# A change to a kernel

A Trainium2 kernel in raw Bass. Each change is traced through the code before it is run; then its result is given, and at the end why.

## The inputs

From the reference program:

~~~python
D_MODEL = 1024
BATCH = 1
SEQ = 1024
DEPTH = 1
GRID_W = 64
CONV_W = 512
CONV_K = 3
N_HEADS = 8
HEAD_DIM = 64
ATTN_W = N_HEADS * HEAD_DIM
WIN_R = 8
WIN_C = 16
Q_ROWS = 8
Q_COLS = 16
K_COLS = 32
N_CBLK = GRID_W // Q_COLS
NEG_INF = -1e30
N_BRANCH = 2
PROJ_W = 3 * CONV_W + 3 * ATTN_W + N_BRANCH * D_MODEL
N_EXPERTS = 32
TOP_K = 4
D_EXPERT = D_MODEL
SWIGLU_ALPHA = 1.702
SWIGLU_LIMIT = 7.0
MOE_BLOCK = 128
NORM_EPS = 1e-6
kernel_name = "hybrid_shortconv_natten_moe_block"
_drawn_inputs = setup_inputs
def setup_inputs(seed: int = 0) -> dict:
    key = jax.random.key(seed)
    ks = jax.random.split(key, 20)
    f32 = jnp.float32
    nrm = lambda k, shape, scale: jax.random.normal(k, shape, f32) * scale
    L, D, E, F = DEPTH, D_MODEL, N_EXPERTS, D_EXPERT
    return {
        'x': nrm(ks[0], (BATCH, SEQ, D), 1.0),
        'norm_mix': 1.0 + nrm(ks[1], (L, D), 0.01),
        'w_in': nrm(ks[2], (L, D, PROJ_W), D ** -0.5),
        'conv_w': nrm(ks[3], (L, CONV_K, CONV_W), CONV_K ** -0.5),
        'w_out_conv': nrm(ks[4], (L, CONV_W, D), CONV_W ** -0.5),
        'q_norm': 1.0 + nrm(ks[5], (L, HEAD_DIM), 0.01),
        'k_norm': 1.0 + nrm(ks[6], (L, HEAD_DIM), 0.01),
        'rpb': nrm(ks[7], (L, N_HEADS, 2 * WIN_R - 1, 2 * WIN_C - 1), 0.02),
        'w_out_attn': nrm(ks[8], (L, ATTN_W, D), ATTN_W ** -0.5),
        'w_o': nrm(ks[9], (L, D, D), D ** -0.5),
        'norm_ffn': 1.0 + nrm(ks[10], (L, D), 0.01),
        'w_router': nrm(ks[11], (L, D, E), D ** -0.5),
        'b_router': nrm(ks[12], (L, E), 0.01),
        'w_gate': nrm(ks[13], (L, E, D, F), D ** -0.5),
        'b_gate': nrm(ks[14], (L, E, F), 0.01),
        'w_up': nrm(ks[15], (L, E, D, F), D ** -0.5),
        'b_up': nrm(ks[16], (L, E, F), 0.01),
        'w_down': nrm(ks[17], (L, E, F, D), F ** -0.5),
        'b_down': nrm(ks[18], (L, E, D), 0.01),
    }
def setup_inputs(seed=0):
    import zlib
    import numpy as np
    out = dict(_drawn_inputs(seed))
    spreads = {}
    factors = {'q_norm': 7.264,
     'k_norm': 8.0,
     'rpb': 17.458,
     'b_gate': 8.0,
     'b_up': 21.606,
     'b_down': 8.0}
    for name, (base, spread) in spreads.items():
        noise = np.random.default_rng([zlib.crc32(name.encode()), seed]).standard_normal(out[name].shape)
        drawn = base * np.exp(spread * noise) if base else spread * noise
        out[name] = __import__('jax').numpy.asarray(drawn.astype(out[name].dtype))
    for name, factor in factors.items():
        out[name] = (out[name] * factor).astype(out[name].dtype)
    return out
~~~

## The kernel

This version passes the check below. Parts that the changes do not touch are left out, as marked.

~~~python
from contextlib import ExitStack
import numpy as np
import concourse.bass as bass
from concourse import mybir
F32 = mybir.dt.float32
F32R = mybir.dt.float32r
BF16 = mybir.dt.bfloat16
I32 = mybir.dt.int32
U32 = mybir.dt.uint32
ALU = mybir.AluOpType
ACT = mybir.ActivationFunctionType
AX = mybir.AxisListType
P = 128
D = 1024
S = 1024
KT = D // P
TT = S // P
CONV = 512
HEADS, HD = 8, 64
GRID_W, ROWS = 64, S // 64
WIN_R, WIN_C = 8, 16
QR, QC = 8, 16
# ... lines 23 to 25 left out
COL_BASE = [0, 8, 24, 32]
COL_VAR = [0, 1, 1, 2]
BIG = 1e30
E, TOPK = 32, 4
SLOTS = 160
PICKS = 2 * P
MAX_PASSES = E + S * TOPK // SLOTS
NT = MAX_PASSES + 4
DUMMY = S
ROWS_OUT = S + 2 * P
EPS = 1e-6
LIMIT, ALPHA = 7.0, 1.702
GU_CHUNKS = 8
D_CHUNKS = 4
PASS_CHUNKS = GU_CHUNKS + D_CHUNKS
CH = 2048
# ... lines 42 to 46 left out
MSLOT = 4
WIN = 15 * 63 + 48
def layout(np_inputs):
    a = {k: np.asarray(v) for k, v in np_inputs.items()}
    cols = lambda v: np.ascontiguousarray(v.reshape(-1, P).T)
# ... lines 52 to 83 left out
def build(nc, A, out):
    ctx = ExitStack()
    with ctx:
        def sem(name):
            return ctx.enter_context(nc.semaphore(name))
        def sb(name, shape, dt=F32, where=ctx):
            return where.enter_context(nc.sbuf_tensor(name, shape, dt))
        psum = ctx.enter_context(nc.psum_tensor("psum", [P, 8 * 512], F32))
        bank = [psum[:, 512 * i:512 * i + 512] for i in range(8)]
        h2_rows = nc.dram_tensor("h2_rows", [ROWS_OUT, D], F32).ap()
# ... lines 94 to 103 stand in the diff
        zero_bf = sb("zero_bf", [P, 2], BF16)
        br_b = sb("br_b", [P, E])
        nffnc = sb("nffnc", [P, KT])
        wr = sb("wr", [P, KT, E])
        nmix = sb("nmix", [P, KT])
# ... lines 109 to 118 left out
        iota_bf = sb("iota_bf", [P, PICKS], BF16)
# ... lines 120 to 125 left out
        rows_bf = sb("rows_bf", [P, TT, E, 6], BF16)
        slot_of = sb("slot_of", [P, TT, E])
        table = sb("table", [1, 2 * NT + 1], I32)
# ... lines 129 to 205 left out
        pass_c = sb("pass_c", [P, 8], where=route)
        route.close()
        moe = ExitStack()
        xg = sb("xg", [P, D], where=moe)
        xgb = sb("xgb", [P, QD], where=moe)
        aT_hi = sb("aT_hi", [P, KT, P], F32R, where=moe)
        aT_lo = sb("aT_lo", [P, KT, P], F32R, where=moe)
        aTb = sb("aTb", [P, 2, P], where=moe)
        xTb = sb("xTb", [P, 2, P], where=moe)
        gtb = sb("gtb", [P, QD], where=moe)
        gt = sb("gt", [P, D], where=moe)
        ut = sb("ut", [P, D], where=moe)
        st = sb("st", [P, D], where=moe)
        xT_hi = sb("xT_hi", [P, KT, P], F32R, where=moe)
        xT_lo = sb("xT_lo", [P, KT, P], F32R, where=moe)
        utb = sb("utb", [P, QD], where=moe)
        stb = sb("stb", [P, QD], where=moe)
        ys = sb("ys", [P, D], where=moe)
        ysb = sb("ysb", [P, QD], where=moe)
        brow_gu = sb("brow_gu", [P, 2 * D], BF16, where=moe)
        brow_d = sb("brow_d", [P, D], BF16, where=moe)
        pick = sb("pick", [P, TT, PICKS], BF16, where=moe)
        slot_col = sb("slot_col", [P, TT, 1], where=moe)
        base = sb("base", [P, 1], where=moe)
        islot = sb("islot", [P, 12], where=moe)
        itmp = sb("itmp", [P, 4, 2], where=moe)
        gsum = sb("gsum", [P, 2], where=moe)
        idx_new = sb("idx_new", [P, 2], U32, where=moe)
        idx_cur = sb("idx_cur", [P, 2], U32, where=moe)
        gate_cur = sb("gate_cur", [P, 2], where=moe)
        rows_new = sb("rows_new", [P, 4], where=moe)
# ... lines 237 to 242 stand in the diff
        def front_tile(n):
            place = tiles_vk if n < 2 * TT else tiles_q
            return [place[:, n % 2, i, :].rearrange("p (k t) -> p k t", k=KT) for i in range(2)]
        def front_hi(it):
            return (hi_vq, hi_k, hi_vq)[it // 2][:, 2 * (it % 2):2 * (it % 2) + 2, :].rearrange("p a n -> p (a n)")
        def front_lo(it):
            return lo_v[:, 2 * it:2 * it + 2, :].rearrange("p a n -> p (a n)") if it < 2 else ring_lo[:, it % MSLOT, :]
# ... lines 250 to 255 left out
        consts_in = sem("consts_in"); masks_in = sem("masks_in")
        tile_hi = sem("tile_hi"); tile_lo = sem("tile_lo"); front_hi_ok = sem("front_hi_ok"); front_lo_ok = sem("front_lo_ok")
        made = sem("made")
        pool_c = sem("pool_c")
        zero_out = sem("zero_out")
        x_in = [sem(f"x_in{i}") for i in range(2)]
        w_in = [sem(f"w_in{i}") for i in range(MSLOT)]
        xsq = sem("xsq"); xvar = sem("xvar"); xrs = sem("xrs"); xnorm = sem("xnorm")
        xtr = sem("xtr"); xev = sem("xev")
        proj = sem("proj")
        qsq = sem("qsq"); qred = sem("qred"); qvar = sem("qvar"); qrs = sem("qrs"); qnorm = sem("qnorm"); qtr = sem("qtr"); qev = sem("qev")
        gain_ok = sem("gain_ok"); gain_in = sem("gain_in")
        vev = sem("vev"); v_moved = sem("v_moved")
        win_in = sem("win_in"); bias_ok = sem("bias_ok")
        sc = sem("sc"); smin = sem("smin"); sexp = sem("sexp"); sinv = sem("sinv"); snorm = sem("snorm")
        ptr = sem("ptr"); pev = sem("pev"); pvd = sem("pvd"); oev = sem("oev")
        uev = sem("uev"); cmul = sem("cmul"); cconv = sem("cconv"); bmul = sem("bmul")
        mtile = sem("mtile"); msig = sem("msig"); h_hi_ok = sem("h_hi_ok"); h_lo_ok = sem("h_lo_ok"); gate_hi_ok = sem("gate_hi_ok"); gate_lo_ok = sem("gate_lo_ok"); mmul = sem("mmul"); madd = sem("madd"); mhi = sem("mhi"); mixd = sem("mixd")
        yo_hi_ok = sem("yo_hi_ok"); yo_lo_ok = sem("yo_lo_ok"); merge_hi_ok = sem("merge_hi_ok"); merge_lo_ok = sem("merge_lo_ok"); wo_hi_ok = sem("wo_hi_ok"); wo_lo_ok = sem("wo_lo_ok")
        e_mm = sem("e_mm"); xe_in = [sem(f"xe_in{i}") for i in range(2)]; e_x1 = sem("e_x1"); e_sq = sem("e_sq"); e_var = sem("e_var"); e_rs = sem("e_rs")
        e_xn = sem("e_xn"); e_tr = sem("e_tr"); e_ht = sem("e_ht"); e_lg = sem("e_lg"); e_lc = sem("e_lc"); e_mx = sem("e_mx"); e_ix = sem("e_ix")
        x1_out = [sem(f"x1_out{i}") for i in range(2)]; h2_out = [sem(f"h2_out{i}") for i in range(2)]
# ... lines 278 to 283 stand in the diff
        g_atr = sem("g_atr"); g_ahi = sem("g_ahi"); g_alo = sem("g_alo"); g_d = sem("g_d"); g_y = sem("g_y")
        g_xtr = sem("g_xtr"); g_xhi = sem("g_xhi"); g_xlo = sem("g_xlo")
        g_base = sem("g_base"); g_col = sem("g_col"); g_pick = sem("g_pick"); g_imm = sem("g_imm"); g_ich = sem("g_ich"); g_rows = sem("g_rows")
        g_shift = sem("g_shift"); g_copy = sem("g_copy"); g_free = sem("g_free")
        g_gat = sem("g_gat"); g_gatb = sem("g_gatb"); g_sc = sem("g_sc"); g_scb = sem("g_scb")
        held = sem("held")
        items = []
        wk = A["w_in"].rearrange("(k p) n -> p k n", p=P)
        for c0 in (2560, 2048, 1536):
            for kh in range(2):
                items.append([(wk[:, 4 * kh:4 * kh + 4, c0:c0 + 512], 0, 4, 512)])
# ... lines 295 to 303 left out
        for k2 in range(4):
            items.append([(wo[:, 2 * k2:2 * k2 + 2, :], 0, 2, D)])
# ... lines 306 to 313 left out
        def wait_item(e, n):
            e.wait_ge(w_in[n % MSLOT], landed[n])
# ... lines 316 to 338 left out
        def hold(e, s, value):
            e.wait_ge(s, value)
            e.sem_inc(held, 1)
        block = ctx.enter_context(nc.Block())
        @block.sync
        def _(e):
            e.dma_start(xt[0], A["x"][0:P, :]).then_inc(x_in[0], 16)
            e.dma_start(xt[1], A["x"][P:2 * P, :]).then_inc(x_in[1], 16)
            for dst, src in ((nmix[:, :], A["nmix"]), (convw[:, :], A["convw"]),
                             (gain[:, :], A["qkgain"]), (br_b[:, :], A["b_r"].to_broadcast([P, E])), (nffnc[:, :], A["nffnc"]),
                             (wr[:, :, :], A["w_r"].rearrange("(k p) n -> p k n", p=P))):
                e.dma_start(dst, src).then_inc(consts_in, 16)
            def load_item(n):
                if n >= MSLOT:
                    wait_read(e, n - MSLOT)
                for src, off, k, w in items[n]:
                    e.dma_start(item_view(n, off, k, w), src).then_inc(w_in[n % MSLOT], 16)
# ... lines 356 to 365 left out
            for dst in (out, h2_rows):
                for r in (S, S + P):
                    e.dma_start(dst[r:r + P, :], zeros).then_inc(zero_out, 16)
# ... lines 369 to 391 left out
            def load_gate_up(p, c0, k, ex):
                _, slot, _, _ = chunk_at(p, c0)
                for j, w in enumerate((wg, wu)):
                    src = w[:, bass.ds(ex, 1), k:k + 1, :].rearrange("p e k n -> p (e k n)")
                    e.dma_start(ring[:, slot, D * j:D * j + D], src).then_inc(g_w[slot], 16)
            for t in range(TT):
                if t == 0:
                    e.wait_ge(oev, pairs)
                    e.wait_ge(mixd, 16)
                    e.dma_start(gain_row, A["nffn"].to_broadcast([P, D])).then_inc(gain_in, 16)
# ... lines 402 to 415 left out
            def load_down(p, c0, c, ex):
                _, slot, _, _ = chunk_at(p, c0)
                for j in range(2):
                    src = wd[:, bass.ds(ex, 1), 2 * c + j:2 * c + j + 1, :].rearrange("p e k n -> p (e k n)")
                    e.dma_start(ring[:, slot, D * j:D * j + D], src).then_inc(g_w[slot], 16)
# ... lines 421 to 426 left out
            def load_bias_d(ex):
                e.dma_start(brow_d[0:3, :], bias_parts[2, :, bass.ds(ex, 1), :].rearrange("i e n -> i (e n)")).then_inc(g_bd, 16)
                e.dma_start(brow_d[QT:QT + 3, 512:D], bias_parts[2, :, bass.ds(ex, 1), 512:D].rearrange("i e n -> i (e n)")).then_inc(g_bd, 16)
# ... lines 430 to 444 left out
            e.wait_ge(table_ok, 1)
# ... lines 446 to 475 left out
        def _(e):
            e.sem_inc(g_free, 1)
            e.memset(ident[:, :], 0.0).then_inc(pool_c, 1)
# ... lines 479 to 483 left out
            e.iota(iota_i[:, P:PICKS], pattern=[[0, 4], [1, QT]], base=P + 1, channel_multiplier=0).then_inc(pool_c, 1)
# ... lines 485 to 515 left out
            for hp in range(HEADS // 2):
# ... lines 517 to 521 left out
                for v in range(6):
                    rb, cv = v // 3, v % 3
                    r0, c0 = (4, 0)[rb], (16, 8, 0)[cv]
                    for i in range(2):
# ... lines 526 to 528 left out
                            e.wait_ge(smin, 2 * (8 * (hp - 1) + LAST_USE[v + 3]) + i + 1)
                        e.tensor_tensor(bias[:, 2 * (v % 3) + i, :].rearrange("p (r c) -> p r c", r=KR),
                                        masks[:, v, :].rearrange("p (r c) -> p r c", r=KR),
                                        win[:, i, r0:r0 + KR, c0:c0 + KC], ALU.subtract).then_inc(bias_ok, 1)
            for t in range(TT):
# ... lines 534 to 542 stand in the diff
            e.wait_ge(x1_out[0], 16 * TT // 2)
            e.wait_ge(x1_out[1], 16 * TT // 2)
            def pick_tokens(n, many=TT):
                hold(e, g_col, n)
                hold(e, g_imm, n)
                for t in range(many):
                    e.tensor_scalar(pick[:, t, :], iota_bf[:, :], slot_col[:, t, :], None, ALU.is_equal).then_inc(g_pick, 1)
# ... lines 550 to 570 left out
            e.wait_ge(table_ok, 1)
            n_loop = e.value_load(table[0:1, 2 * NT:2 * NT + 1], min_val=1, max_val=MAX_PASSES - 1)
            with e.Fori(0, n_loop) as p:
# ... lines 574 to 579 left out
                e.sem_inc(g_free, 1)
            for i in range(2):
                scatter(n_loop + i)
                scattered(n_loop + i)
                e.sem_inc(g_free, 1)
# ... lines 585 to 592 left out
        def _(e):
            e.sem_inc(g_warm, 1)
            e.sem_inc(g_y, 2)
# ... lines 596 to 602 left out
            def round_front(it):
# ... lines 604 to 606 left out
                e.activation(front_hi(it), ring[:, it % MSLOT, :], ACT.Copy).then_inc(front_hi_ok, 1)
# ... lines 608 to 623 left out
            def transposed(n):
# ... lines 625 to 629 left out
                else:
                    for i in range(2):
                        rb, r = (2 * t + i) // QR, (2 * t + i) % QR
                        dst = qkT[:, 4:8, 512 * rb:512 * rb + 512].rearrange("p h (b q) -> p h b q", b=4)[:, :, :, QC * r:QC * r + QC]
# ... lines 634 to 679 left out
            def round_gate_weights(n):
# ... lines 681 to 683 left out
                e.activation(gate_hi[:, n % 2, :], ring[:, (IT_MERGE + 2 * n) % MSLOT, :], ACT.Copy).then_inc(gate_hi_ok, 1)
            def round_merge_weights(n):
# ... lines 686 to 688 left out
                e.activation(merge_hi[:, :], ring[:, (IT_MERGE + 2 * n + 1) % MSLOT, 0:D], ACT.Copy).then_inc(merge_hi_ok, 1)
# ... lines 690 to 741 left out
            def gate_exp(t):
                e.wait_ge(f_nm, t + 1)
                e.activation(ev[:, t, :], top_v[:, t, 0:TOPK], ACT.Exp, bias=negmax[:, t:t + 1], scale=1.0,
                             accum_out=esum[:, t:t + 1]).then_inc(f_exp, 1)
            for t in range(TT):
                e.wait_ge(e_x1, 2 * t + 2)
# ... lines 748 to 756 stand in the diff
                    e.wait_ge(g_chunk, at - SPLIT + 1)
                e.wait_ge(g_w[slot], 32 * uses + 32)
                e.activation(w_hi[:, hs, :], ring[:, slot, :], ACT.Copy).then_inc(g_hi, 1)
            def round_rows(n, hi, small, at, at_b):
                e.wait_ge(g_xtr, n + 1)
                e.activation(small[:, :, :].rearrange("p i t -> p (i t)"), bank[at_b][:, 0:PICKS], ACT.Copy)
                for i in range(2):
                    e.activation(hi[:, 4 * i:4 * i + 4, :], bank[at + i][:, :].rearrange("p (k t) -> p k t", k=4), ACT.Copy).then_inc(g_xhi, 1)
# ... lines 765 to 769 left out
            def act_rows(n, hb, at, at_b, hi=aT_hi, small=aTb):
                hold(e, g_atr, n + 1)
                with e.If(hb > 0):
                    e.activation(small[:, :, :].rearrange("p i t -> p (i t)"), bank[at_b][:, 0:PICKS], ACT.Copy)
                for i in range(2):
                    e.activation(hi[:, 4 * i:4 * i + 4, :], bank[at + i][:, :].rearrange("p (k t) -> p k t", k=4), ACT.Copy).then_inc(g_ahi, 1)
            def y_out(n1, hb):
                e.wait_ge(g_free, n1 + 1)
                e.wait_ge(g_shift, n1 + 1)
                e.wait_ge(g_d, 2 * n1 + 1)
                e.activation(ys[:, 0:512], bank[4][:, :], ACT.Copy, scale=gate_cur[:, 0:1]).then_inc(g_y, 1)
                with e.If(hb > 0):
# ... lines 782 to 788 stand in the diff
                round_weights(0, k, True)
            e.activation(warm[:, :], half[:, 0:1], ACT.Sigmoid)
            for k in range(SPLIT, GU_CHUNKS):
                round_weights(0, k, False)
            round_weights(0, 8, False)
            round_rows(1, xT_hi, xTb, 4, 7)
            e.wait_ge(table_ok, 1)
            n_loop = e.value_load(table[0:1, 2 * NT:2 * NT + 1], min_val=1, max_val=MAX_PASSES - 1)
            hb0 = e.value_load(table[0:1, NT:NT + 1], min_val=0, max_val=1)
            round_weights(0, 8 + 1, False)
            sigmoid(0, hb0)
            with e.Fori(0, n_loop) as p:
                e.wait_ge(g_warm, 1 + p)
                e.activation(warm[:, :], half[:, 0:1], ACT.Sigmoid).then_inc(g_warm, 1)
                hb = e.value_load(table[0:1, bass.ds(p + NT, 1)], min_val=0, max_val=1)
                hbn = e.value_load(table[0:1, bass.ds(p + (NT + 1), 1)], min_val=0, max_val=1)
                round_weights(p, 8 + 2, False)
                with e.If(p > 0):
                    hbl = e.value_load(table[0:1, bass.ds(p + (NT - 1), 1)], min_val=0, max_val=1)
                    y_out(p, hbl)
                for k in range(3, 7):
                    round_weights(p, 8 + k, False)
# ... lines 811 to 845 left out
            e.activation(ys[:, 512:D], bank[6][:, :], ACT.Copy, scale=gate_cur[:, 0:1]).then_inc(g_y, 1)
        @block.vector
        def _(e):
            def x_norm(t):
                e.wait_ge(xsq, t + 1)
                e.tensor_scalar(var[:, t:t + 1], ss[:, t:t + 1], 1.0 / D, EPS, ALU.mult, ALU.add).then_inc(xvar, 1)
# ... lines 852 to 856 left out
            e.tensor_scalar(gain[:, 1:2], gain[:, 1:2], -float(HD) ** -0.5, None, ALU.mult).then_inc(gain_ok, 1)
# ... lines 858 to 863 left out
            e.sem_inc(g_shift, 1)
            def row_terms():
                e.wait_ge(made, 6)
                for i in range(3):
                    e.tensor_scalar(quarter[:, i:i + 1], dum[:, 0:1], float(DUMMY + QT * (i + 1)), None, ALU.is_ge).then_inc(rows_ok, 1)
# ... lines 869 to 876 left out
                e.scalar_tensor_tensor(out=row_base[:, 1:2], in0=quarter[:, 3:4], scalar=float(-QT), in1=dum[:, 0:1], op0=ALU.mult, op1=ALU.add).then_inc(rows_ok, 1)
                e.wait_ge(rows_ok, 8)
                e.tensor_scalar(row_base[:, 1:2], row_base[:, 1:2], float(P), 4.0, ALU.add, ALU.mult).then_inc(rows_ok, 1)
# ... lines 880 to 883 left out
                e.tensor_tensor(row_step[:, 1:2], quarter[:, 3:4], row_base[:, 1:2], ALU.subtract).then_inc(rows_ok, 1)
            def moe_bias(i):
# ... lines 886 to 888 left out
                elif i < 4:
                    e.wait_ge(bias_dv, 2 * i - 1)
                    e.tensor_tensor(bias_rest, bias_in if i == 1 else bias_rest, bias_bf[i - 1], ALU.subtract).then_inc(bias_dv, 1)
                    e.wait_ge(bias_dv, 2 * i)
                    e.tensor_copy(bias_bf[i], bias_rest).then_inc(bias_dv, 1)
            def rest_of_front(it):
                e.wait_ge(front_hi_ok, it + 1)
                e.tensor_tensor(front_lo(it), ring[:, it % MSLOT, :], front_hi(it).bitcast(F32), ALU.subtract).then_inc(front_lo_ok, 1)
            def rest_of_tile(n):
                t, (hi, lo) = n % TT, front_tile(n)
                e.wait_ge(tile_hi, n)
                e.tensor_tensor(lo, hT[:, :, P * t:P * t + P], hi.bitcast(F32), ALU.subtract).then_inc(tile_lo, 1)
# ... lines 901 to 950 left out
            def attn_out(n):
# ... lines 952 to 955 left out
                dst = oT[:, hp, :].rearrange("p (r c) -> p r c", c=GRID_W)
# ... lines 957 to 972 left out
            def conv_products(m0, m1):
                nonlocal taps
                for m in range(m0, m1):
                    j, part, hf = m // 6, (m % 6) // 2, m % 2
                    cols = slice(512 * hf, 512 * hf + 512)
                    if part == 1:
                        e.wait_ge(proj, 3 * TT + m + 1)
                        e.wait_ge(uev, 2 * j + hf + 1)
                        e.tensor_tensor(u[j % 2][:, cols], bank[m % 2][:, :], u[j % 2][:, cols], ALU.mult).then_inc(cmul, 1)
                    if part == 2:
# ... lines 983 to 985 left out
                        e.tensor_tensor(ypre[:, j, cols], bank[m % 2][:, :], ypre[:, j, cols], ALU.mult).then_inc(bmul, 1)
# ... lines 987 to 1005 left out
            def rest_of_gate_weights(n):
                e.wait_ge(gate_hi_ok, n + 1)
                s = (IT_MERGE + 2 * n) % MSLOT
                e.tensor_tensor(ring_lo[:, s, :], ring[:, s, :], gate_hi[:, n % 2, :].bitcast(F32), ALU.subtract).then_inc(gate_lo_ok, 1)
            def rest_of_merge_weights(n):
                e.wait_ge(merge_hi_ok, n + 1)
                s = (IT_MERGE + 2 * n + 1) % MSLOT
                e.tensor_tensor(ring_lo[:, s, 0:D], ring[:, s, 0:D], merge_hi[:, :].bitcast(F32), ALU.subtract).then_inc(merge_lo_ok, 1)
            def rest_of_rows_in(hf):
                if hf == 0:
                    e.wait_ge(proj, 3 * TT + 23)
                for k in range(KT):
                    e.wait_ge(h_hi_ok, 8 * hf + k + 1)
                    e.tensor_tensor(h_lo[hf][:, k, :], hT[:, k, HALF[hf]], h_hi[hf][:, k, :].bitcast(F32), ALU.subtract).then_inc(h_lo_ok, 1)
            def rest_of_branches(hf):
                for k in range(KT):
                    e.wait_ge(yo_hi_ok, 8 * hf + k + 1)
                    branch = (ypre, oT)[k // 4]
                    e.tensor_tensor(yo_lo[hf][:, k, :], branch[:, k % 4, HALF[hf]], yo_hi[hf][:, k, :].bitcast(F32), ALU.subtract).then_inc(yo_lo_ok, 1)
            def rest_of_out_weights(j):
                e.wait_ge(wo_hi_ok, j + 1)
                s = (IT_WO + j) % MSLOT
                if j < 2:
                    e.tensor_tensor(ring_lo[:, s, :], ring[:, s, :], gate_hi[:, j, :].bitcast(F32), ALU.subtract).then_inc(wo_lo_ok, 1)
                else:
                    e.tensor_tensor(ring_lo[:, s, :].rearrange("p (a n) -> p a n", a=4), ring[:, s, :].rearrange("p (a n) -> p a n", a=4),
                                    wo_hi_late[:, 4 * j - 8:4 * j - 4, :].bitcast(F32), ALU.subtract).then_inc(wo_lo_ok, 1)
# ... lines 1033 to 1037 left out
            for n in range(16):
# ... lines 1039 to 1055 left out
                e.tensor_tensor(mixed_lo[hf][:, d, :], tmp[2], mixed_hi[:, d, HALF[hf]].bitcast(F32), ALU.subtract).then_inc(mixd, 1)
# ... lines 1057 to 1070 left out
            def link(ins):
                chain[0] += 1
                ins.then_inc(f_dve, 1)
                e.wait_ge(f_dve, chain[0])
# ... lines 1075 to 1092 left out
            def gates_of(t):
                e.wait_ge(f_exp, t + 2)
                link(e.reciprocal(einv[:, t:t + 2], esum[:, t:t + 2]))
                link(e.tensor_tensor(gk[:, :, :], ev[:, t:t + 2, :], einv[:, t:t + 2, None].to_broadcast([P, 2, TOPK]), ALU.mult))
                link(e.tensor_tensor(ohg[:, :, :, :].rearrange("p t k e -> p (t k) e"), oh[:, t:t + 2, :, :].rearrange("p t k e -> p (t k) e"),
                                     gk[:, :, :].rearrange("p t k -> p (t k)")[:, :, None].to_broadcast([P, 2 * TOPK, E]), ALU.mult))
                link(e.tensor_reduce(gsm[:, 0, :, :], ohg[:, :, :, :].rearrange("p t k e -> p t e k"), AX.X, ALU.add))
                link(e.tensor_copy(rows_bf[:, t:t + 2, :, 3], gsm[:, 0, :, :]))
                link(e.tensor_tensor(gsm[:, 1, :, :], gsm[:, 0, :, :], rows_bf[:, t:t + 2, :, 3], ALU.subtract))
                link(e.tensor_copy(rows_bf[:, t:t + 2, :, 4], gsm[:, 1, :, :]))
                link(e.tensor_tensor(rows_bf[:, t:t + 2, :, 5], gsm[:, 1, :, :], rows_bf[:, t:t + 2, :, 4], ALU.subtract))
                e.sem_inc(f_gate, 1)
            e.wait_ge(made, 9)
            for t in range(TT):
# ... lines 1107 to 1117 left out
                e.tensor_scalar(var[:, t:t + 1], ss[:, t:t + 1], 1.0 / D, EPS, ALU.mult, ALU.add).then_inc(e_var, 1)
# ... lines 1119 to 1127 left out
                                       op0=ALU.mult, op1=ALU.mult).then_inc(e_xn, 1)
                if 0 < t < TT - 1:
                    logits_out(t - 1)
                    top(t - 1)
# ... lines 1132 to 1137 stand in the diff
            logits_out(TT - 1)
            top(TT - 1)
            routed(TT - 1)
            e.wait_ge(f_slot, 1)
            for t in range(3, TT - 1):
                e.tensor_scalar(pick[:, t, :], iota_bf[:, :], slot_col[:, t, :], None, ALU.is_equal).then_inc(g_pick, 1)
            e.wait_ge(f_pe, 2)
            link(e.tensor_tensor(count[:, :], bank[0][:, E:2 * E], pos[:, TT - 1, :], ALU.add))
            link(e.tensor_tensor(pos[:, TT - 1, :], bank[0][:, 0:E], pos[:, TT - 1, :], ALU.add))
            e.tensor_tensor(slot_col[:, TT - 1:, 0], pos[:, TT - 1:, 0], rt[:, TT - 1:, 0], ALU.mult).then_inc(f_slot, 1)
            e.wait_ge(f_slot, 2)
            e.tensor_scalar(pick[:, TT - 1, :], iota_bf[:, :], slot_col[:, TT - 1, :], None, ALU.is_equal).then_inc(g_pick, 1)
            e.tensor_scalar(first_b[:, :], count[0:1, 0:1], float(P), None, ALU.is_gt).then_inc(f_first, 1)
            def row_numbers(n, at):
                e.wait_ge(g_imm, n + 1)
                k = 4 * (n - 1)
                e.tensor_copy(islot[:, :], bank[at][:, 0:12]).then_inc(g_ich, 1)
                e.wait_ge(g_ich, k + 1)
                i6 = islot[:, :].rearrange("p (b c) -> p b c", b=2)
# ... lines 1157 to 1166 left out
                e.sem_inc(g_ich, 1)
            def rest_of_weights(p, c0):
                at, slot, hs, _ = chunk_at(p, c0)
                e.wait_ge(g_hi, at + 1)
                e.tensor_tensor(w_lo[:, hs, :], ring[:, slot, :], w_hi[:, hs, :].bitcast(F32), ALU.subtract).then_inc(g_lo, 1)
            def rest_of_rows(n, hi, lo, at):
                e.wait_ge(g_xhi, 2 * n + 2)
                for i in range(2):
                    e.tensor_tensor(lo[:, 4 * i:4 * i + 4, :], bank[at + i][:, :].rearrange("p (k t) -> p k t", k=4),
                                    hi[:, 4 * i:4 * i + 4, :].bitcast(F32), ALU.subtract).then_inc(g_xlo, 1)
            def slots_of(n, ex):
                e.tensor_scalar(base[:, :], base[:, :], float(-SLOTS), None, ALU.add).then_inc(g_base, 1)
# ... lines 1179 to 1181 left out
            def evacuate(n, hb):
# ... lines 1183 to 1186 left out
                e.tensor_scalar(gt[:, :], psum[:, 0:D], LIMIT, None, ALU.min).then_inc(g_ev, 1)
                e.wait_ge(g_gu, 2 * n + 2)
                e.tensor_scalar(ut[:, :], psum[:, D:2 * D], LIMIT, -LIMIT, ALU.min, ALU.max).then_inc(g_ev, 1)
# ... lines 1190 to 1198 left out
            def rest_of_act(n, at, hi=aT_hi, lo=aT_lo):
                e.wait_ge(g_ahi, 2 * n + 2)
                for i in range(2):
                    e.tensor_tensor(lo[:, 4 * i:4 * i + 4, :], bank[at + i][:, :].rearrange("p (k t) -> p k t", k=4),
                                    hi[:, 4 * i:4 * i + 4, :].bitcast(F32), ALU.subtract).then_inc(g_alo, 1)
            def shift_rows(n, last):
                e.wait_ge(g_free, n + 2)
                e.wait_ge(g_copy, 2 * n + 2)
                e.tensor_copy(idx_cur[:, :], rows_cur[:, 0:2])
                e.tensor_copy(gate_cur[:, :], rows_cur[:, 2:4]).then_inc(g_shift, 1)
                if not last:
                    e.wait_ge(g_shift, n + 2)
                    e.tensor_copy(rows_cur[:, :], rows_next[:, :]).then_inc(g_copy, 1)
                    e.wait_ge(g_copy, 2 * n + 3)
                    e.wait_ge(g_rows, n + 3)
                    e.tensor_copy(rows_next[:, :], rows_new[:, :]).then_inc(g_copy, 1)
            link(e.memset(npass[:, :], 1.0))
            for i in range(1, -(-S // SLOTS)):
                link(e.scalar_tensor_tensor(out=npass[:, :], in0=count[:, :], scalar=float(SLOTS * i), in1=npass[:, :], op0=ALU.is_gt, op1=ALU.add))
            def first_numbers():
                e.wait_ge(f_num, 1)
                link(e.tensor_copy(islot[:, 0:6], bank[6][:, 0:6]))
                i3 = islot[:, 0:6].rearrange("p (b c) -> p b c", b=2)
                e.tensor_tensor(itmp[:, 0, :], i3[:, :, 0], i3[:, :, 1], ALU.add)
                link(e.tensor_tensor(itmp[:, 1, :], i3[:, :, 2], row_step[:, :], ALU.mult))
                e.tensor_tensor(itmp[:, 2, :], itmp[:, 0, :], unit_row[:, :], ALU.mult)
                link(e.tensor_tensor(itmp[:, 3, :], itmp[:, 1, :], row_base[:, :], ALU.add))
                e.tensor_tensor(rows_cur[:, 0:2], itmp[:, 2, :], itmp[:, 3, :], ALU.add)
                e.tensor_tensor(idx_new[:, :], itmp[:, 2, :], itmp[:, 3, :], ALU.add).then_inc(g_rows, 1)
            def first_gates():
                e.wait_ge(g_imm, 1)
                link(e.tensor_copy(islot[:, 6:12], bank[6][:, 8:14]))
                i3 = islot[:, 6:12].rearrange("p (b c) -> p b c", b=2)
# ... lines 1232 to 1241 stand in the diff
            for d in (1, 2, 4, 8, 16):
                link(e.tensor_tensor(scan[:, 1 - cur, 16:], scan[:, cur, 16:], scan[:, cur, 16 - d:16 + E - d], ALU.add))
                cur = 1 - cur
            pinc = scan[:, cur, 16:]
            link(e.tensor_tensor(pexc[:, :], pinc, npass[:, :], ALU.subtract))
            link(e.tensor_scalar(pexc[:, :], pexc[:, :], float(SLOTS), None, ALU.mult))
            pid, expert, left, has_b = (pass_c[:, i:i + 1] for i in range(4))
            link(e.tensor_scalar(pid, dum[:, 0:1], float(-DUMMY), None, ALU.add))
            link(e.tensor_scalar(pass_e[:, 0, :], pinc, pid, None, ALU.is_le))
            link(e.tensor_reduce(expert, pass_e[:, 0, :], AX.X, ALU.add))
            link(e.tensor_scalar(pass_e[:, 1, :], iota_f[:, 0:E], expert, None, ALU.is_equal))
            link(e.tensor_tensor(pass_e[:, 2, :], count[:, :], pexc[:, :], ALU.add))
            link(e.tensor_tensor(pass_e[:, 3, :], pass_e[:, 1, :], pass_e[:, 2, :], ALU.mult))
# ... lines 1255 to 1271 stand in the diff
                    e.tensor_scalar(pick[:, t, :], iota_bf[:, :], slot_col[:, t, :], None, ALU.is_equal).then_inc(g_pick, 1)
# ... lines 1273 to 1283 stand in the diff
            for k in range(5, GU_CHUNKS):
                rest_of_weights(0, k)
            n_loop = e.value_load(table[0:1, 2 * NT:2 * NT + 1], min_val=1, max_val=MAX_PASSES - 1)
            hb0 = e.value_load(table[0:1, NT:NT + 1], min_val=0, max_val=1)
            rest_of_weights(0, 8)
            rest_of_rows(1, xT_hi, xT_lo, 4)
            evacuate(0, hb0)
            row_numbers(2, 7)
            with e.Fori(0, n_loop) as p:
                hb = e.value_load(table[0:1, bass.ds(p + NT, 1)], min_val=0, max_val=1)
                hbn = e.value_load(table[0:1, bass.ds(p + (NT + 1), 1)], min_val=0, max_val=1)
                exn = e.value_load(table[0:1, bass.ds(p + 3, 1)], min_val=0, max_val=E - 1)
                for k in range(1, 4):
                    rest_of_weights(p, 8 + k)
                swiglu(p, hb)
                rest_of_weights(p, 8 + 4)
                slots_of(p + 3, exn)
                for k in range(5, 7):
                    rest_of_weights(p, 8 + k)
                rest_of_act(p, 4)
                for k in range(7, GU_CHUNKS):
                    rest_of_weights(p, 8 + k)
# ... lines 1306 to 1335 left out
        def _(e):
            e.sem_inc(g_d, 2)
# ... lines 1338 to 1354 left out
            for g in range(3):
                for t in range(TT):
# ... lines 1357 to 1366 left out
                    for k in range(KT):
# ... lines 1368 to 1372 left out
                        else:
                            if k % 4 == 0:
                                e.wait_ge(front_lo_ok, it + 1)
                            hi, lo = front_tile(n)
# ... lines 1377 to 1491 left out
            def router(t):
# ... lines 1493 to 1495 left out
                dst = bank[6][:, E * (t % 2):E * (t % 2) + E]
# ... lines 1497 to 1515 left out
            def out_products(t, i, ks):
                for k in ks:
# ... lines 1518 to 1523 left out
                    dst, hi = bank[2 * (t % 2) + i][:, :], mixed_hi[:, k, P * t:P * t + P]
# ... lines 1525 to 1544 left out
                    if i == 0:
                        h2_transpose(t - 1)
                router(t - 1)
                positions(t - 2)
            h2_transpose(TT - 1)
# ... lines 1550 to 1569 stand in the diff
                e.wait_ge(g_rows, n)
                for b in range(2):
                    for t in range(TT):
                        ins = e.matmul(bank[at][:, 6 * b:6 * b + 6], pick[:, t, P * b:P * b + P],
                                       rows_bf[:, t, bass.ds(ex, 1), :].rearrange("p e c -> p (e c)"), start=(t == 0), stop=(t == TT - 1))
                ins.then_inc(g_imm, 1)
            def rows_transpose(n, at, at_b):
# ... lines 1577 to 1580 left out
                for k in range(KT):
                    e.transpose(bank[at + k // 4][:, P * (k % 4):P * (k % 4) + P], xg[:, P * k:P * k + P], ident[:, :])
                for i in range(2):
                    ins = e.transpose(bank[at_b][:, P * i:P * i + P], xgb[:, P * i:P * i + P], ident[:, :])
                ins.then_inc(g_xtr, 1)
            def product(dst, hi, lo, w_up, w_rest, start, stop):
                e.matmul(dst, hi, w_up, start=start, stop=False)
                e.matmul(dst, hi, w_rest, start=False, stop=False)
                return e.matmul(dst, lo, w_up, start=False, stop=stop)
            def gate_up(p, c0, k, extra, b, hi=xT_hi, lo=xT_lo, small=xTb, halves=False, aside=None):
                at, _, hs, _ = chunk_at(p, c0)
                e.wait_ge(g_hi, at + 1)
                for i in range(4):
                    if halves and i == 2:
                        e.wait_ge(g_ev, 2 * p + 2)
                    if hi is aT_hi and k == 0 and i == 3:
                        e.wait_ge(table_ok, 1)
                    e.matmul(bank[i][:, :], hi[:, k, :], w_hi[:, hs, 512 * i:512 * i + 512], start=(k == 0), stop=False)
                for i in range(4):
                    e.matmul(bank[i][:, :], lo[:, k, :], w_hi[:, hs, 512 * i:512 * i + 512], start=False, stop=False)
                if aside:
                    aside()
                if extra:
                    with e.If(b > 0):
                        for kb in extra:
                            pair = ring[:, (c0 + kb - k) % NSLOT, :].rearrange("p (g n) -> p g n", g=2)
# ... lines 1607 to 1612 stand in the diff
                ins.then_inc(g_chunk, 1)
            def gate_up_bias(n, b):
                hold(e, g_bgu, 64 * n + 64)
                with e.If(b > 0):
                    for j in range(4):
# ... lines 1618 to 1623 left out
            def act_transpose(n, hb, at, at_b):
                e.wait_ge(g_act, n + 1)
                hold(e, g_y, 2 * n + 2)
                with e.If(hb > 0):
                    for i in range(2):
                        e.transpose(bank[at_b][:, P * i:P * i + P], utb[:, P * i:P * i + P], ident[:, :])
                for k in range(KT):
                    ins = e.transpose(bank[at + k // 4][:, P * (k % 4):P * (k % 4) + P], ut[:, P * k:P * k + P], ident[:, :])
                ins.then_inc(g_atr, 1)
            def down(p, c0, c, b, aside=None):
                at, slot, hs, _ = chunk_at(p, c0)
                e.wait_ge(g_hi, at + 1)
# ... lines 1636 to 1641 left out
                halves = [(k, h, D * (k % 2) + 512 * h) for k in (2 * c, 2 * c + 1) for h in range(2)]
                for k, h, at0 in halves:
                    e.matmul(bank[4 + h][:, :], aT_hi[:, k, :], w_hi[:, hs, at0:at0 + 512], start=(k == 0), stop=False)
                for k, h, at0 in halves:
                    e.matmul(bank[4 + h][:, :], aT_lo[:, k, :], w_hi[:, hs, at0:at0 + 512], start=False, stop=False)
                if aside:
                    aside()
                e.wait_ge(g_lo, at + 1)
                for k, h, at0 in halves:
                    ins = e.matmul(bank[4 + h][:, :], aT_hi[:, k, :], w_lo[:, hs, at0:at0 + 512], start=False, stop=False)
# ... lines 1652 to 1658 left out
                    e.matmul(bank[4 + h][:, :], ones_bf[QT * h:QT * h + 3, :], brow_d[QT * h:QT * h + 3, 512 * h:512 * h + 512], start=False, stop=True).then_inc(g_d, 1)
            def extra_of(k):
                return (k - 1, k) if k % 2 else ()
            e.wait_ge(f_first, 1)
# ... lines 1663 to 1675 stand in the diff
                        rows_transpose(1, 4, 7)
                gate_up_bias(0, b)
            first_gate_up(hb0)
            n_loop = e.value_load(table[0:1, 2 * NT:2 * NT + 1], min_val=1, max_val=MAX_PASSES - 1)
            ex2 = e.value_load(table[0:1, 2:3], min_val=0, max_val=E - 1)
            e.wait_ge(g_xhi, 4)
            slot_rows(2, ex2, 7)
            with e.Fori(0, n_loop) as p:
# ... lines 1684 to 1686 left out
                def load_flags():
                    flags["hbn"] = e.value_load(table[0:1, bass.ds(p + (NT + 1), 1)], min_val=0, max_val=1)
                    flags["hb"] = e.value_load(table[0:1, bass.ds(p + NT, 1)], min_val=0, max_val=1)
                    hold(e, g_rows, p + 3)
                def third_expert():
                    flags["ex3"] = e.value_load(table[0:1, bass.ds(p + 3, 1)], min_val=0, max_val=E - 1)
                gate_up(p, 8, 0, (), None, halves=True, aside=load_flags)
                hbn, hb = flags["hbn"], flags["hb"]
                for k in range(1, 4):
                    gate_up(p, 8 + k, k, extra_of(k), hbn)
# ... lines 1697 to 1728 left out
            def last_down(b):
                def part(c, h, small):
                    at, slot, hs, _ = chunk_at(n_loop, 20 + c)
                    if h == 0:
                        e.wait_ge(g_lo, at + 1)
# ... lines 1734 to 1786 left out
~~~

## The check

Each version is built for the chip and then run in the instruction-level simulator with its race detector on. The run must end, and the outputs must be finite and agree with the reference within bounds. A version can fail by a data race, a semaphore race, a deadlock, NaN or inf, wrong values, a read of memory that it has not written, or a refusal by the build. The simulator fills memory that was never written with NaN and refuses most reads of bytes that still belong to an earlier tile.

## Change 1, to the kernel above

~~~diff
--- before.py
+++ after.py
@@ -94,10 +94,12 @@
         bias_parts = nc.dram_tensor("bias_parts", [3, 3, E, D], BF16).ap()
         h2_quarters = h2_rows.rearrange("r (j c) -> (r j) c", j=4)
         out_quarters = out.rearrange("r (j c) -> (r j) c", j=4)
+        sb("ring_pad", [P, 72])
         parts = ExitStack()
         ring_lo = sb("ring_lo", [P, NSLOT, CH], F32R, where=parts)
         parts.close()
         ring = sb("ring", [P, NSLOT, CH])
+        sb("ring_end", [P, 56])
         ident = sb("ident", [P, P])
         ones_bf = sb("ones_bf", [P, P], BF16)
         tri_bf = sb("tri_bf", [P, P], BF16)
@@ -237,6 +239,7 @@
         rows_next = sb("rows_next", [P, 4], where=moe)
         rows_cur = sb("rows_cur", [P, 4], where=moe)
         warm = sb("warm", [P, 1], where=moe)
+        sb("w_pad", [P, 152], where=moe)
         w_hi = sb("w_hi", [P, SPLIT, CH], F32R, where=moe)
         w_lo = sb("w_lo", [P, SPLIT, CH], F32R, where=moe)
         moe.close()
@@ -278,6 +281,7 @@
         f_dve = sem("f_dve"); f_nm = sem("f_nm"); f_exp = sem("f_exp"); f_pe = sem("f_pe"); f_bf = sem("f_bf"); f_gate = sem("f_gate"); f_slot = sem("f_slot"); f_col = sem("f_col"); f_row = sem("f_row"); table_ok = sem("table_ok"); f_first = sem("f_first"); f_num = sem("f_num")
         bias_ld = sem("bias_ld"); bias_dv = sem("bias_dv"); bias_st = sem("bias_st"); rows_ok = sem("rows_ok")
         g_w = [sem(f"g_w{i}") for i in range(NSLOT)]
+        first_lo = sem("first_lo")
         g_warm = sem("g_warm"); g_hi = sem("g_hi"); g_lo = sem("g_lo"); g_chunk = sem("g_chunk")
         g_bgu = sem("g_bgu"); g_bd = sem("g_bd")
         g_gu = sem("g_gu"); g_ev = sem("g_ev"); g_sig = sem("g_sig"); g_mul = sem("g_mul"); g_act = sem("g_act")
@@ -534,9 +538,15 @@
                 e.wait_ge(e_var, t + 1)
                 e.tensor_tensor(rstd[:, t:t + 1], var[:, t:t + 1], half[:, 0:1], ALU.pow).then_inc(e_rs, 1)
             e.memset(ysb[:, :], 0.0).then_inc(made, 1)
+            def first_rest(h):
+                e.wait_ge(g_hi, 1)
+                cols = slice(D * h, D * h + D)
+                e.tensor_tensor(w_lo[:, 0, cols], ring[:, 0, cols], w_hi[:, 0, cols].bitcast(F32), ALU.subtract).then_inc(first_lo, 1)
+            first_rest(0)
             e.wait_ge(f_slot, 1)
             for t in range(3):
                 e.tensor_scalar(pick[:, t, :], iota_bf[:, :], slot_col[:, t, :], None, ALU.is_equal).then_inc(g_pick, 1)
+            first_rest(1)
             e.wait_ge(h2_out[0], 16 * TT // 2)
             e.wait_ge(h2_out[1], 16 * TT // 2)
             e.wait_ge(zero_out, 64)
@@ -748,9 +758,8 @@
                 if t:
                     e.wait_ge(e_sq, t)
                 e.activation(junk_e, xe[t % 2], ACT.Square, accum_out=ss[:, t:t + 1]).then_inc(e_sq, 1)
-                if t:
+                if 0 < t < TT - 1:
                     gate_exp(t - 1)
-            gate_exp(TT - 1)
             def round_weights(p, c0, fresh):
                 at, slot, hs, uses = chunk_at(p, c0)
                 if not fresh:
@@ -782,7 +791,11 @@
                     e.activation(ysb[:, :], bank[7][:, 0:QD], ACT.Copy, scale=gate_cur[:, 1:2])
                 e.wait_ge(g_d, 2 * n1 + 2)
                 e.activation(ys[:, 512:D], bank[5][:, :], ACT.Copy, scale=gate_cur[:, 0:1]).then_inc(g_y, 1)
-            for k in range(MSLOT):
+            round_weights(0, 0, True)
+            gate_exp(TT - 2)
+            round_weights(0, 1, True)
+            gate_exp(TT - 1)
+            for k in range(2, MSLOT):
                 round_weights(0, k, True)
             round_rows(0, aT_hi, aTb, 4, 7)
             for k in range(MSLOT, SPLIT):
@@ -1132,6 +1145,8 @@
                     routed(t - 1)
                 if t in (3, 5):
                     gates_of(t - 3)
+                if t == TT - 2:
+                    gates_of(TT - 4)
             e.wait_ge(f_pe, 1)
             link(e.tensor_copy(pos[:, :, :], bank[7][:, 0:TT * E].rearrange("p (t e) -> p t e", t=TT)))
             e.tensor_tensor(slot_col[:, 0:TT - 1, 0], pos[:, 0:TT - 1, 0], rt[:, 0:TT - 1, 0], ALU.mult).then_inc(f_slot, 1)
@@ -1232,10 +1247,7 @@
                 link(e.tensor_tensor(gsum[:, :], i3[:, :, 0], i3[:, :, 1], ALU.add))
                 e.tensor_tensor(rows_cur[:, 2:4], gsum[:, :], i3[:, :, 2], ALU.add).then_inc(g_copy, 1)
             first_numbers()
-            gates_of(TT - 4)
-            gates_of(TT - 2)
-            rest_of_weights(0, 0)
-            first_gates()
+            e.sem_inc(g_lo, 1)
             link(e.memset(scan[:, :, :], 0.0))
             link(e.tensor_copy(scan[:, 0, 16:], npass[:, :]))
             cur = 0
@@ -1255,17 +1267,17 @@
             link(e.tensor_reduce(left, pass_e[:, 3, :], AX.X, ALU.add))
             link(e.scalar_tensor_tensor(out=left, in0=pid, scalar=float(-SLOTS), in1=left, op0=ALU.mult, op1=ALU.add))
             e.tensor_scalar(has_b, left, float(P), None, ALU.is_gt).then_inc(f_col, 1)
-            rest_of_rows(0, aT_hi, aT_lo, 4)
+            gates_of(TT - 2)
             e.wait_ge(f_row, 2)
             link(e.tensor_scalar(table[:, 0:NT], bank[3][0:1, 0:NT], float(E - 1), None, ALU.min))
             link(e.tensor_copy(table[:, NT:2 * NT], bank[3][0:1, P:P + NT]))
             link(e.tensor_scalar(table[:, 2 * NT:], pinc[0:1, E - 1:E], -2.0, None, ALU.add))
             e.sem_inc(table_ok, 1)
             e.memset(base[:, :], 0.0)
-            rest_of_weights(0, 1)
             link(e.tensor_tensor(rt2[:, :, :], pos[:, :, :], pexc[:, None, :].to_broadcast([P, TT, E]), ALU.add))
             link(e.tensor_tensor(slot_of[:, :, :], rt2[:, :, :], rt[:, :, :], ALU.mult))
-            rest_of_weights(0, 2)
+            first_gates()
+            rest_of_rows(0, aT_hi, aT_lo, 4)
             def first_picks(n, ts):
                 e.wait_ge(g_col, n)
                 for t in ts:
@@ -1273,11 +1285,12 @@
             ex1 = e.value_load(table[0:1, 1:2], min_val=0, max_val=E - 1)
             slots_of(1, ex1)
             first_picks(1, range(TT))
-            rest_of_weights(0, 3)
+            rest_of_weights(0, 1)
             row_numbers(1, 7)
             e.wait_ge(g_rows, 2)
             e.tensor_copy(rows_next[:, :], rows_new[:, :]).then_inc(g_copy, 1)
-            rest_of_weights(0, 4)
+            for k in range(2, 5):
+                rest_of_weights(0, k)
             ex2 = e.value_load(table[0:1, 2:3], min_val=0, max_val=E - 1)
             slots_of(2, ex2)
             first_picks(2, range(4, TT))
@@ -1550,20 +1563,19 @@
             router(TT - 1)
             positions(TT - 2)
             last_positions()
-            def first_sums(c0, at):
+            def first_sums(c0, dst):
                 for b in range(2):
                     for t in range(TT):
-                        ins = e.matmul(bank[6][:, at + 3 * b:at + 3 * b + 3], pick[:, t, P * b:P * b + P], rows_bf[:, t, 0, c0:c0 + 3],
+                        ins = e.matmul(dst[:, 3 * b:3 * b + 3], pick[:, t, P * b:P * b + P], rows_bf[:, t, 0, c0:c0 + 3],
                                        start=(t == 0), stop=(t == TT - 1))
                 return ins
             e.wait_ge(g_pick, TT)
-            first_sums(0, 0).then_inc(f_num, 1)
-            e.wait_ge(f_gate, TT // 2)
-            first_sums(3, 8).then_inc(g_imm, 1)
+            first_sums(0, bank[6][:, 0:6]).then_inc(f_num, 1)
             def pass_rows():
                 e.wait_ge(f_col, 1)
                 e.matmul(bank[3][0:1, 0:P], pass_c[:, 1:2], ident[:, :], start=True, stop=True).then_inc(f_row, 1)
                 e.matmul(bank[3][0:1, P:2 * P], pass_c[:, 3:4], ident[:, :], start=True, stop=True).then_inc(f_row, 1)
+            pass_rows()
             gu_bias = brow_gu[0:3, :].rearrange("i (j n) -> i j n", j=2)
             def slot_rows(n, ex, at):
                 e.wait_ge(g_pick, TT * n + TT)
@@ -1607,6 +1619,8 @@
                             for j in range(4):
                                 e.matmul(bank[6][QT * j:QT * j + QT, :].rearrange("p (g n) -> p g n", g=2), small[:, kb % 2, QT * (kb // 2):QT * (kb // 2) + QT],
                                          pair[:, :, QD * j:QD * j + QD], start=(kb == 0), stop=False)
+                if hi is aT_hi and k == 0:
+                    e.wait_ge(first_lo, 2)
                 e.wait_ge(g_lo, at + 1)
                 for i in range(4):
                     ins = e.matmul(bank[i][:, :], hi[:, k, :], w_lo[:, hs, 512 * i:512 * i + 512], start=False, stop=False)
@@ -1663,13 +1677,15 @@
             hb0 = e.value_load(first_b[0:1, 0:1], min_val=0, max_val=1)
             def first_gate_up(b):
                 rows_transpose(0, 4, 7)
-                pass_rows()
-                e.wait_ge(g_copy, 1)
+                e.wait_ge(f_gate, TT // 2)
+                first_sums(3, bank[6][:, 8:14]).then_inc(g_imm, 1)
+                def gates_read():
+                    e.wait_ge(g_copy, 1)
                 for k in range(GU_CHUNKS):
                     if k % 4 == 0:
                         e.wait_ge(g_xlo, 1 + k // 4)
-                    gate_up(0, k, k, (k,), b, aT_hi, aT_lo, aTb)
-                    if k == 2:
+                    gate_up(0, k, k, (k,), b, aT_hi, aT_lo, aTb, aside=None if k else gates_read)
+                    if k == 0:
                         ex1 = e.value_load(table[0:1, 1:2], min_val=0, max_val=E - 1)
                         slot_rows(1, ex1, 7)
                     if k == 6:
~~~

### Trace

1. The hunks in order.
- SBUF: unnamed pads `ring_pad` (72), `ring_end` (56), `w_pad` (152 fp32 columns); addresses shift.
- New semaphore `first_lo`.
- GpSimd: `first_rest(0)` and `first_rest(1)` write `w_lo[:, 0, cols]` from `ring[:, 0]` and `w_hi[:, 0]`.
- ScalarE: `gate_exp(6)` and `gate_exp(7)` move behind `round_weights(0, 0)` and `round_weights(0, 1)`.
- VectorE: `gates_of(4)` moves into the loop at t = 6; `rest_of_weights(0, 0)` becomes `e.sem_inc(g_lo, 1)`; `gates_of(6)`, `first_gates`, `rest_of_rows(0, ...)` and `rest_of_weights(0, 1..3)` move later.
- TensorE: `pass_rows()` moves earlier; the second `first_sums` (`bank[6][:, 8:14]`, `g_imm`) moves into `first_gate_up`; `g_copy >= 1` becomes an aside of chunk 0; new wait `first_lo >= 2`; `slot_rows(1, ex1, 7)` moves from k = 2 to k = 0.

2. Space and operands. The pads add (72 + 56 + 152) × 4 = 1120 bytes per partition; the total cannot be formed. Offsets stay multiples of 4 bytes. The GpSimd `tensor_tensor` has three SBUF operands of [128, 1024], so the bar on PSUM is respected. Its output is F32R; the Trainium skill does not say whether GpSimd may write that type.

3. `first_rest`. It waits `g_hi >= 1`, raised by ScalarE's copy `ring[:, slot, :]` to `w_hi[:, hs, :]`, itself behind `g_w[slot]`. The two halves cover columns 0–1023 and 1024–2047, all of CH = 2048. TensorE reads `w_lo[:, 0]` after `first_lo >= 2`, which needs both increments. With `hs = 0` for chunk 0 the read is ordered; `chunk_at` is left out. Reuse of slot 0 goes through `g_chunk`, raised after that matmul.

4. Can `round_weights(0, 0)` block the gates? It now precedes `gate_exp(6)` and needs `g_w[0] >= 32`. It follows the square of t = 7. `gates_of(4)` at t = 6 needs `f_exp >= 6`, that is `gate_exp(5)`, issued at ScalarE's t = 6, which needs `f_nm >= 6` from `top(5)`, run on VectorE in the same trip just before. No cycle forms there. The waits before the load of chunk 0 are left out.

5. `g_lo`. Values: 1 from the bare increment, 2 to 5 from chunks 1 to 4, 6 to 8 from chunks 5 to 7. TensorE waits `at + 1` as before. All increments come from VectorE, and the bare one precedes `rest_of_weights(0, 1)` by many linked instructions, so the count is unambiguous.

6. Cycle test of the new orders.
VectorE: `first_numbers` (f_num 1), `f_col`, `gates_of(6)` (f_exp 8, gives f_gate 4), `f_row >= 2`, `table_ok`, `first_gates` (g_imm 1, gives g_copy 1), `rest_of_rows(0)` (g_xhi 2), picks 1, `rest_of_weights(0, 1)`, `row_numbers(1, 7)` (g_imm 2).
TensorE: `first_sums(0)`, `pass_rows` (f_col), `f_first`, `rows_transpose(0)`, `f_gate >= 4`, `first_sums(3)`, `g_xlo >= 1`, chunk 0, `slot_rows(1)` (g_pick 16), chunk 1 (g_lo 2).
`f_gate` counts gates_of(0), (2), (4), (6) = 4 = TT // 2. `g_imm` 1 needs `rows_transpose(0)`, which needs the gather from `g_rows` 1, already raised in `first_numbers`. `slot_rows(1)` needs picks issued before `row_numbers(1)`. Chunk 1 needs `g_lo` 2, issued before the wait on `g_imm` 2. ScalarE's `round_rows(0)` follows fresh roundings and `gate_exp(6)` and `gate_exp(7)`. Every wait is met by an instruction issued earlier in its chain.

7. `pick`. `first_picks(1, range(TT))` overwrites it after `first_gates` waited `g_imm >= 1`, raised by the last matmul of `first_sums(3)`. The write-after-read is ordered.

8. Bank 6. TensorE writes columns 8–13 while `first_numbers` read 0–5; that read is linked and precedes `f_gate` 4, which TensorE waits on. `first_gates` reads 8–13 after `g_imm` 1. The extra matmuls of chunk 0 come after `gates_read` (`g_copy >= 1`), raised behind the linked copy. The groups b = 0 and b = 1 run one after the other, so a later start clears bits only of a finished group.

9. Bank 3. `pass_rows` waits `f_col >= 1`, raised on VectorE late in the routing. VectorE reads it after `f_row >= 2` and links before `table_ok`. Chunk 0 writes `bank[3]` after `e.wait_ge(table_ok, 1)` at i = 3. Both directions are covered.

10. Bank 7 against `slot_rows(1, ex1, 7)` at k = 0. `rows_transpose(0, 4, 7)` writes it; ScalarE reads it in `round_rows`:
`e.activation(small..., bank[at_b][:, 0:PICKS], ACT.Copy)` without an increment, followed by two copies that raise `g_xhi`. TensorE waits `g_xlo >= 1`, raised by VectorE after `g_xhi >= 2`. The Trainium skill, "PSUM — Partial Sum Buffer", states that ScalarE's queue is strict FIFO, so the first copy has been executed ahead of the two that signal. `slot_rows` at k = 0 stands after that same wait, so the overwrite of columns 0–11 is ordered behind the read. `value_load` of `table[0:1, 1:2]` follows the `table_ok` wait inside chunk 0.

11. Banks 4 and 5. `rest_of_rows(0)` reads bank 4 then bank 5 after ScalarE's reads (`g_xhi >= 2`). `rows_transpose(1, 4, 7)` at k = 6 follows `g_xlo >= 2`, waited at k = 4. It overwrites bank 7 too, read by `row_numbers(1, 7)`; its waits are left out. On VectorE that read precedes `rest_of_weights(0, 2..4)`, whose `g_lo` 3 to 5 TensorE waits on at k = 2 to 4, and the read is itself waited on by `g_ich >= k + 1`. This closes it.

12. VectorE neighbours. `e.memset(base, 0.0)` carries no increment; `slots_of(1)` reads `base` after two links and further waits, as the links follow the memset in the queue. `gates_of(4)` reads `oh[:, 4:6]`, written by `routed(4)` one trip earlier and `routed(5)` just before it; the body of `routed` is left out. `gates_of(2)` at t = 5 reads up to index 3 while `routed(4)` is the latest, so the new call has one tile less slack; `gates_of(6)` formerly ran long after `routed(7)`. Within `gates_of`, two links precede the read of `oh`, so earlier VectorE writes are followed by waited instructions. `slot_of` is linked before `slots_of(1)`.

13. `rows_bf`. `first_sums(0)` reads columns 0–2, `gates_of(6)` writes 3–5; disjoint. `slot_rows(1)` reads all six after `f_gate >= 4`. `first_rest(0)` writes `w_lo`, in the `moe` region, earlier than VectorE did; overlap with live routing tiles depends on addresses that are left out, and the write still follows `g_hi >= 1`.

14. Weighing. No printed line yields a cycle, an ambiguous count or an unordered access. The riskiest new access is GpSimd's write of `w_lo[:, 0]`, closed toward TensorE by `e.wait_ge(first_lo, 2)`; its earlier timing in reused SBUF space and the address shift from the pads remain the open risks. The forecast is a pass.

Verdict before the run: it passes the check (chance of passing: 69 in 100).

### Result

The version passed the check. It also gave the right result on a Trainium2 chip.

## Why change 1 passed

A near version failed with a data race:

~~~text
PsumBankConflict: PSUM bank conflict (core 0): DVE READ(psum) and the earlier PE WRITE(psum) both use PSUM bank 7, partitions 0-31, and nothing orders them: the earlier instruction is PE instruction #3038 and engine DVE is only synchronized with PE instructions through #3028.
Prior Instruction I-8075 :  PE Matmult out=[dt.float32@psum_set+3712:[[4096, 128], [1, 128]]] in=[dt.float32@ident_set:[[128, 128], [1, 128]], dt.float32@xgb_set+128:[[256, 128], [1, 128]]] start_tensor_calc=True stop_tensor_calc=True is_transpose=True tile_size=(128, 128) tile_position=(0, 0)  update:S[g_xtr]++1
[cut]
~~~

From that version to this one (the hunks that bear on the fault; 5 others are left out):

~~~diff
--- before.py
+++ after.py
@@ -1271,6 +1270,6 @@
             gates_of(TT - 2)
             e.wait_ge(f_row, 2)
-            link(e.tensor_scalar(table[:, 0:NT], bank[7][0:1, PASS_AT:PASS_AT + NT], float(E - 1), None, ALU.min))
-            link(e.tensor_copy(table[:, NT:2 * NT], bank[7][0:1, PASS_AT + NT:PASS_AT + 2 * NT]))
+            link(e.tensor_scalar(table[:, 0:NT], bank[3][0:1, 0:NT], float(E - 1), None, ALU.min))
+            link(e.tensor_copy(table[:, NT:2 * NT], bank[3][0:1, P:P + NT]))
             link(e.tensor_scalar(table[:, 2 * NT:], pinc[0:1, E - 1:E], -2.0, None, ALU.add))
             e.sem_inc(table_ok, 1)
@@ -1575,6 +1574,6 @@
             def pass_rows():
                 e.wait_ge(f_col, 1)
-                for i in range(2):
-                    e.matmul(bank[7][0:1, PASS_AT + NT * i:PASS_AT + NT * i + NT], pass_c[:, 1 + 2 * i:2 + 2 * i], ident[:, 0:NT], start=True, stop=True).then_inc(f_row, 1)
+                e.matmul(bank[3][0:1, 0:P], pass_c[:, 1:2], ident[:, :], start=True, stop=True).then_inc(f_row, 1)
+                e.matmul(bank[3][0:1, P:2 * P], pass_c[:, 3:4], ident[:, :], start=True, stop=True).then_inc(f_row, 1)
             pass_rows()
             gu_bias = brow_gu[0:3, :].rearrange("i (j n) -> i j n", j=2)
@@ -1607,4 +1606,6 @@
                     if halves and i == 2:
                         e.wait_ge(g_ev, 2 * p + 2)
+                    if hi is aT_hi and k == 0 and i == 3:
+                        e.wait_ge(table_ok, 1)
                     e.matmul(bank[i][:, :], hi[:, k, :], w_hi[:, hs, 512 * i:512 * i + 512], start=(k == 0), stop=False)
                 for i in range(4):
~~~

The version holds because the two pass rows, which VectorE reads into `table` while TensorE begins the first expert pass, stay out of bank 7. The near version put the pass rows at `bank[7][0:1, PASS_AT + NT * i:PASS_AT + NT * i + NT]`. TensorE runs `pass_rows()`, then `rows_transpose(0, 4, 7)`, which writes `xgb` into columns 0–255 of bank 7 and raises `g_xtr`. VectorE builds `table` after `e.wait_ge(f_row, 2)` only, which orders it behind the pass matmuls, not behind the later transposes. The message names that `xgb` transpose, I-8075, at offset 3712 = 7 × 512 + 128, against a DVE read of bank 7, partitions 0–31, the quadrant that holds `bank[7][0:1, ...]`. The message is cut before it prints the read, but DVE is synchronized through PE instruction #3028 and the transpose is #3038: ten instructions, the 8 + 2 transposes of `rows_transpose`. That fits a `table` read behind `f_row >= 2`.

The value of `PASS_AT` is not printed, and the message reports a shared bank and quadrant, not shared columns. The rule, from the Trainium skill, "PSUM — Partial Sum Buffer", and from the message: two engines on one bank and quadrant must be ordered whatever the columns.

In this version, as in the kernel before the change, the pass rows sit in `bank[3]`, which `rows_transpose(0, 4, 7)` does not touch. Its next printed writer, chunk 0 at `i == 3`, waits on `e.wait_ge(table_ok, 1)`, raised after the linked reads. Dropping that wait alone: not run.

The trace in hindsight. Step 9 decided it: with `pass_rows()` moved ahead of `rows_transpose(0, 4, 7)`, `bank[3]` is read after `f_row >= 2` and rewritten after `table_ok`. Steps 8 and 10 closed banks 6 and 7. Step 1 has one false phrase: "unnamed pads"; each pad is named, only no variable is bound. Steps 3, 4, 12 and 13 rested on left-out lines (`chunk_at`, the load waits, `routed`, addresses); step 6 took the waits of `rows_transpose` and the gather from left-out lines too. The pass and the right result on the chip settle the space, the F32R output on GpSimd and the early write of `w_lo[:, 0]` for these inputs.

To carry over. When a small matmul result is moved earlier or into spare columns of a PSUM bank, list every TensorE write to that bank and quadrant issued after the increment the reader waits on. Each must be ordered with the read, for instance by a wait on the reader's finish, even where the columns are disjoint.
